# A change to a kernel

A Trainium2 kernel in raw Bass. Each change is traced through the code before it is run; then its result is given, and at the end why.

## The inputs

From the reference program:

~~~python
D_MODEL = 1024
BATCH = 1
SEQ = 512
DEPTH = 2
N_META = 16
D_MIX = D_MODEL
ATTN_WIDTH = D_MIX // 2
CONV_CH = D_MIX - ATTN_WIDTH
N_ATTN_HEADS = 4
V_HEAD_DIM = ATTN_WIDTH // N_ATTN_HEADS
HEAD_DIM = V_HEAD_DIM // 2
QK_WIDTH = N_ATTN_HEADS * 2 * HEAD_DIM
IN_WIDTH = 2 * QK_WIDTH + ATTN_WIDTH + 2 * CONV_CH
CONV_WIDTH = 31
D_FF = -(-8 * D_MODEL // (3 * 256)) * 256
ROPE_THETA = 10000.0
Q_BLOCK = 128
NORM_EPS = 1e-5
DEPTH_2 = 1
DN_HEADS = 8
DN_HEAD_DIM = 128
DN_W = DN_HEADS * DN_HEAD_DIM
DN_CONV = 4
DN_CHUNK = 64
NSA_HEADS = 16
NSA_GROUPS = 4
NSA_REP = NSA_HEADS // NSA_GROUPS
NSA_HEAD_DIM = 64
NSA_W = NSA_HEADS * NSA_HEAD_DIM
NSA_KV_W = NSA_GROUPS * NSA_HEAD_DIM
CMP_LEN = 32
CMP_STRIDE = 16
CMP_HIDDEN = 2 * NSA_HEAD_DIM
SLC_LEN = 64
SLC_TOPK = 8
WINDOW = 256
ATT_QBLK = 128
SLC_QBLK = 64
D_FF_2 = 4 * D_MODEL
IN_WIDTH_2 = 4 * DN_W + 2 * DN_HEADS + NSA_W + 6 * NSA_KV_W + 3 * NSA_HEADS + 2 * D_MODEL
EPS = 1e-6
NEG = -1e30
FORCE = 1e9
def setup_inputs(seed=0):
    out = dict(first_inputs(seed))
    for name, value in second_inputs(seed + 1).items():
        if name != "x":
            out[name + "_2"] = value
    return out
def setup_inputs(seed=0):
    import zlib
    import numpy as np
    out = dict(_drawn_inputs(seed))
    spreads = {}
    factors = {'b_glu': 3.426,
     'conv_ln_g': 3.503,
     'conv_ln_b': 3.98,
     'lam_q1': 3.204,
     'subln_g': 3.186,
     'norm_mix_2': 4.225,
     'dn_out_norm_2': 8.0,
     'nsa_q_norm_2': 26.397,
     'nsa_k_norm_cmp_2': 64.0,
     'nsa_k_norm_slc_2': 41.985,
     'nsa_k_norm_win_2': 43.698,
     'cmp_pos_k_2': 8.0,
     'cmp_pos_v_2': 28.416,
     'norm_mlp_2': 12.164,
     'norm2_g': 2.799}
    for name, (base, spread) in spreads.items():
        noise = np.random.default_rng([zlib.crc32(name.encode()), seed]).standard_normal(out[name].shape)
        drawn = base * np.exp(spread * noise) if base else spread * noise
        out[name] = __import__('jax').numpy.asarray(drawn.astype(out[name].dtype))
    for name, factor in factors.items():
        out[name] = (out[name] * factor).astype(out[name].dtype)
    return out
~~~

## The kernel

This version passes the check below. Parts that the changes do not touch are left out, as marked.

~~~python
import math
from contextlib import ExitStack
import numpy as np
import concourse.bass as bass
from concourse import mybir
F32 = mybir.dt.float32
F32R = mybir.dt.float32r
ALU = mybir.AluOpType
ACT = mybir.ActivationFunctionType
AX = mybir.AxisListType
ds = bass.ds
P = 128
D = 1024
KD = D // P
# ... lines 15 to 21 left out
DEPTH = 2
# ... lines 23 to 42 left out
def first_constants():
# ... lines 44 to 52 left out
    return {
# ... lines 54 to 59 left out
        "eps6": np.full((P, 1), 1e-6, np.float32),
# ... lines 61 to 82 left out
HG = 4
# ... lines 84 to 123 left out
def hybrid_blocks(nc, A, table1, table2, out):
# ... lines 125 to 127 left out
    with ExitStack() as ctx:
# ... lines 129 to 139 left out
        ident, rot, cos, sin, causal, eps5, eps6, lam_init, lam_rest = (
            const1[:, a:a + n] for a, n in tab1.values())
        ones = keep("ones", [P, 2])
# ... lines 143 to 152 left out
        rms = keep("rms", [P, 32])
        rstd = keep("rstd", [P, 32])
# ... lines 155 to 171 left out
        x_tok = put("x_tok", [P, 4, D], work)
        meta_tok = put("meta_tok", [N_META, D], work + 16 * D)
        rows_vec = put("rows_vec", [111, P], work + 20 * D)
        rows_conv = put("rows_conv", [TAPS * 4, DEPTH, P], work + 20 * D + 512)
        rows_dn = put("rows_dn", [P, P], work + 20 * D + 1536)
        rows_first = put("rows_first", [KD, P], work + 20 * D + 2048)
        first_sq = put("first_sq", [P, KD, T1], work + 20 * D + 3072)
# ... lines 179 to 243 left out
        mlp_sum = put("mlp_sum", [P, SEQ], tmp + 8192)
# ... lines 245 to 301 left out
        y_tok = put("y_tok", [P, NT2, D], tmp)
        x2_dram = nc.dram_tensor("x2_dram", (P, KD, SEQ), F32, kind="Internal").ap()
        gate_dram = nc.dram_tensor("gate_dram", (2 * KD, P, SEQ), F32, kind="Internal").ap()
        ps = ctx.enter_context(nc.psum_tensor("ps", [P, 8, 512], F32))
# ... lines 306 to 321 left out
        sq_ready = sem("sq_ready")
        sq_dve = sem("sq_dve")
        sums_done = sem("sums_done")
        rms_ready = sem("rms_ready")
        rstd_ready = sem("rstd_ready")
        rows_ready = sem("rows_ready")
# ... lines 328 to 463 left out
        Q0, M0, X0 = DEPTH * 26, 2 * DEPTH, DEPTH
# ... lines 465 to 497 left out
        def wide(x, shape, axis):
            return x.unsqueeze(axis).to_broadcast(shape)
# ... lines 500 to 538 left out
        VEC = {"norm1": 0, "norm2": 8, "a_bias": 16, "gate_bias": 20, "conv_b": 24, "ln_g": 28,
# ... lines 540 to 542 left out
        def _(sp):
# ... lines 544 to 548 left out
            sp.dma_start(x_tok[:, :, 512:D], x_rows[:, :, 512:D]).then_inc(setup_in, 16)
# ... lines 550 to 649 left out
        def _(pe):
# ... lines 651 to 655 left out
            def row_sums(idx):
                pe.wait_ge(sq_dve, idx + 1)
                for a, w in ((0, 512), (512, LAST)):
                    last = nc.tensor.matmul(ln_rows_at[:, a:a + w], ones[:, 0:1].to_broadcast([P, P]),
                                            square_sum[:, a:a + w], start=True, stop=True)
                last.then_inc(sums_done, 1)
            def spread(col, at, rows):
                for t in range(NT1):
                    p0, n = tok_tile(t)
                    last = nc.tensor.matmul(rows[:, p0:p0 + n], col[:, at + t:at + t + 1].to_broadcast([P, P]),
# ... lines 666 to 686 left out
            for pair in range(2):
                for l in range(DEPTH):
                    q, k = (vec_cols[0:64, LAM + 4 * pair + 2 * i + l:LAM + 4 * pair + 2 * i + l + 1] for i in range(2))
                    last = nc.tensor.matmul(ps[:, 7, P + 2 * pair + l:P + 2 * pair + l + 1], q.to_broadcast([64, P]), k,
                                            start=True, stop=True)
            last.then_inc(lam_step, 1)
            for l in range(DEPTH):
                first = l * PANELS_L
                def glu_pair(n, glu_at, hn_at, p=0, idx=None, adds=None, parts=HALVES):
                    for s in range(2):
# ... lines 697 to 710 left out
                        for j, oc, a, w, count in parts:
# ... lines 712 to 715 left out
                            if idx is not None and s and j >= 2:
                                pe.wait_ge(rms_ready, idx + 1)
# ... lines 718 to 724 left out
                def value_columns():
                    pe.wait_ge(gate_scaled, l * GLUS + 8)
                    pe.wait_ge(rstd_ready, l * 2 + 1)
                    for t in range(NT1):
                        p0, n = tok_tile(t)
                        last = nc.tensor.matmul(ps[0:n, 3, t:t + 1], rstd_rows[0:1, p0:p0 + n], ones[0:1, 0:1],
# ... lines 731 to 778 left out
                def conv_mean_rows():
                    pe.wait_ge(conv_done, l * 3 + 3)
                    pe.wait_ge(taps_added, l * GROUPS1 + GROUPS1)
                    for c in range(4):
                        for a, w in ((0, 512), (512, LAST)):
                            last = nc.tensor.matmul(ln_rows_at[:, a:a + w], ones[:, 0:1].to_broadcast([P, P]),
# ... lines 785 to 787 left out
                def conv_square_rows():
                    pe.wait_ge(ln_sq, l + 1)
                    pe.wait_ge(rope_done, l * KD + KD)
                    for a, w in ((0, 512), (512, LAST)):
                        last = nc.tensor.matmul(ln_rows_at[:, a:a + w], ones[:, 0:1].to_broadcast([P, P]),
# ... lines 793 to 893 left out
                def head_sums1(hd):
                    pe.wait_ge(sub_sq, l * 4 + (hd + 1))
                    for t in range(NT1):
                        c = NT1 * hd + t
                        last = nc.tensor.matmul(ps[:, 4, c:c + 1], sq[:, hd % 2, P * t:P * t + P], ones[:, 0:1],
                                                start=False, stop=True, skip_group_check=True)
                    last.then_inc(sub_stat, 1)
                def head_rows1(hd):
# ... lines 902 to 905 left out
                    spread(rstd, NT1 * hd, line[:, 1024 * (hd % 2):1024 * (hd % 2) + T1]).then_inc(sub_rows, 1)
# ... lines 907 to 959 left out
            def norm_sums(x, at):
                for t in range(NT2):
                    last = nc.tensor.matmul(ps[:, 6, at + t:at + t + 1], x[:, tile(t)], ones[:, 0:1], start=True, stop=True)
                return last
            def spread2(col, at, bank):
                for t in range(NT2):
                    last = nc.tensor.matmul(ps[:, bank, tile(t)], col[:, at + t:at + t + 1].to_broadcast([P, P]), ident,
                                            start=True, stop=True)
                return last
            def column_sums(c, at, bank=6):
                for t in range(NT2):
                    last = nc.tensor.matmul(ps[:, bank, at + t:at + t + 1], sq[:, c % 2, tile(t)], ones[:, 0:1],
# ... lines 972 to 977 left out
            pe.wait_ge(sq_dve, M0 + 1)
            norm_sums(square_sum[:, N_META:T1], 0)
            norm_sums(gained_sum[:, N_META:T1], NT2).then_inc(sums_done, 1)
            pe.wait_ge(rms_ready, M0 + 1)
            spread2(rstd, 12, 4).then_inc(rows_ready, 1)
            spread2(rstd, 8, 5).then_inc(rows_ready, 1)
            pe.wait_ge(w_split, N0 + 3)
            pe.wait_ge(ws_ready, 1)
            for k in range(KD):
                pe.wait_ge(hn_ready, (M0 + 1) * KD + k + 1)
# ... lines 988 to 1008 left out
            for c in range(24):
# ... lines 1010 to 1019 left out
                if c == 6:
# ... lines 1021 to 1024 left out
                    nc.tensor.matmul(ps[:, 6, 2 * NC:4 * NC], ones[:, 0:1].to_broadcast([P, P]), g_half.rearrange(flat),
# ... lines 1026 to 1190 left out
            def key_rows_of(m):
                if m >= 2:
                    pe.wait_ge(n_scaled, m - 1)
                for t in range(NT2):
                    for i in range(2):
                        c = 2 * (NT2 * m + t) + i
                        last = nc.tensor.matmul(ps[HD * i:HD * (i + 1), 4 + m % 2, tile(t)],
                                                n_rstd[:, c:c + 1].to_broadcast([P, HD]), ident, start=True, stop=True)
# ... lines 1199 to 1237 left out
            nc.tensor.matmul(ps[:, 5, 0:P], n_rstd[:, 96:97].to_broadcast([P, P]), ident, start=True, stop=True
# ... lines 1239 to 1337 left out
                    last = nc.tensor.matmul(out_sums()[:, tile(a)], vc[:, g, tile(a)], pc_t, start=False, stop=True,
                                            skip_group_check=True)
                last.then_inc(pv2_done, 1)
            def gate_fill(f, chunks):
                pn = PN_GATE + f // 2
                if chunks[0] == 0:
                    if f % 2 == 0:
                        pe.wait_ge(w_split, N0 + pn + 3)
                    if f:
                        pe.wait_ge(gate_copied, f)
                    else:
                        pe.wait_ge(nsa_copied, 24)
                for k in chunks:
                    last = product(ps[:, 7, :], pn % 2, k, f % 2, hx(hn_hi, k, 0, SEQ), hx(hn_lo, k, 0, SEQ),
                                   k == 0, k == KD - 1)
                if chunks[-1] == KD - 1:
                    last.then_inc(products_done, 1)
            value_fill(16)
            head_sums(11)
            pe.wait_ge(nsa_copied, 16)
            pe.wait_ge(n_scaled, 4)
            selected_scores(0)
            value_fill(17)
            value_fill(18)
            window_scores(0)
            for f in range(19, 24):
                value_fill(f)
            pe.wait_ge(nsa_copied, 24)
            for u in range(UNITS):
                if u + 1 < UNITS:
                    selected_scores(u + 1)
                selected_out(u)
                gate_fill(u, range(1, 2))
                window_out(u)
                gate_fill(u, range(4, KD))
            def first_mixed(chunks):
                for k in chunks:
                    pe.wait_ge(o_ready, k + 1)
                    for n in range(2):
                        last = product(ps[:, n, :], PN_MDN % 2, k, n, odn_hi[:, k, :], odn_lo[:, k, :], k == 0, k == KD - 1)
                        if k == KD - 1:
                            last.then_inc(products_done, 1)
            pe.wait_ge(w_split, N0 + PN_MDN + 3)
            first_mixed(range(KD))
            pe.wait_ge(gate_copied, UNITS)
            pe.wait_ge(o_taken, UNITS)
            pe.wait_ge(p_t_ready, len(turn_no))
            for m, (pn, hi, lo) in enumerate(((PN_MDN, odn_hi, odn_lo), (PN_MNS, nq_hi, nq_lo))):
                for c in range(0 if m else 2, KD):
                    if c % 2 == 0:
                        pe.wait_ge(w_split, N0 + pn + c // 2 + 3)
                    if c == 0:
                        pe.wait_ge(o_ready, KD * m + KD)
                    if m:
                        pe.wait_ge(merged_part, c + 1)
                    fill(c, (pn + c // 2) % 2, c % 2, hi.rearrange(flat), lo.rearrange(flat))
            pe.wait_ge(merged_part, 16)
            for f in range(KD):
                if f % 2 == 0:
                    pe.wait_ge(w_split, N0 + PN_WO + f // 2 + 3)
                for k in range(KD):
                    if f == 0:
                        pe.wait_ge(merged_ready, k + 1)
                    last = product(ps[:, f, :], f // 2 % 2, k, f % 2, hx(hn_hi, k, 0, SEQ), hx(hn_lo, k, 0, SEQ),
# ... lines 1402 to 1410 stand in the diff
                for f in range(2):
                    last = product(ps[:, f, :], 0, k, f, hx(hn_hi, k, 0, SEQ), hx(hn_lo, k, 0, SEQ), k == 0, k == KD - 1)
                    if k == KD - 1:
                        last.then_inc(products_done, 1)
            pe.wait_ge(w_split, N0 + PN_UP[0] + 4)
            for f in range(2, 4):
                pe.wait_ge(relu_sq_ready, f + 1)
                fill(f, 1, f % 2, hn_hi, hn_lo)
            for part in range(2):
                with pe.Fori(1 - part, 4) as i:
                    for f in range(4):
                        if f % 2 == 0:
                            pe.wait_ge(w_split, i * 2 + (N0 + PN_UP[part] + f // 2 + 3))
                        if part:
                            pe.wait_ge(x2_added, KD + f + 1)
                        pe.wait_ge(relu_sq_ready, i * 4 + (16 * part + f + 1))
                        fill(f, f // 2, f % 2, hn_hi, hn_lo)
                def down(slot, kf, c, kk, first=False):
                    w0 = D * kk + P * c
                    x_hi = f_hi[:, kf, :].rearrange(flat)
                    x_lo = f_lo[:, kf, :].rearrange(flat)
                    for j, (w, x) in enumerate(((whi, x_hi), (whi, x_lo), (wlo, x_hi))):
                        last = nc.tensor.matmul(ps[:, c, :], w[:, slot, w0:w0 + P], x,
                                                start=(first and j == 0), stop=False, skip_group_check=True)
                    return last
                if part:
                    pe.wait_ge(x2_added, 2 * KD)
                first_panel = N0 + PN_DN[part]
                pe.wait_ge(f_ready, 16 * part + 4 + 2)
                pe.wait_ge(w_split, first_panel + 3)
                for kk in range(2):
                    for c in (4, 5, 6, 7, 0, 1, 2, 3):
                        if kk == 0 and c < 4:
                            pe.wait_ge(relu_sq_ready, 16 * part + 16 + c + 1)
                        last = down(0, slice(kk, kk + 1), c, kk, kk == 0)
                last.then_inc(products_done, 1)
                pe.wait_ge(w_split, first_panel + 4)
                for kk in range(2):
                    for c in range(KD):
                        last = down(1, slice(2 + kk, 3 + kk), c, kk)
                last.then_inc(products_done, 1)
                pe.wait_ge(f_ready, 16 * part + 16 + 2)
                with pe.Fori(1, 3) as i:
                    for s in range(2):
                        pe.wait_ge(w_split, i * 2 + (first_panel + s + 3))
                        for kk in range(2):
                            for c in range(KD):
                                last = down(s, ds(i * 4 + (2 * s + kk), 1), c, kk)
                        last.then_inc(products_done, 1)
                pe.wait_ge(w_split, first_panel + 6 + 3)
                for kk in range(2):
                    for c in range(KD):
                        last = down(0, slice(12 + kk, 13 + kk), c, kk)
                last.then_inc(products_done, 1)
                def turned_back(c):
                    pe.wait_ge(x2_added, 2 * KD + c + 1)
                    for t in range(NT2):
                        last = nc.tensor.transpose(ps[:, c, tile(t)], x2[:, c, tile(t)], ident)
                    last.then_inc(y_turned, 1)
                pe.wait_ge(w_split, first_panel + 7 + 3)
                for c in range(KD):
                    for kk in range(2):
                        last = down(1, slice(14 + kk, 15 + kk), c, kk)
                    last.then_inc(products_done, 1)
# ... lines 1475 to 1479 left out
        def _(act):
# ... lines 1481 to 1513 left out
            def norm(idx):
                nc.scalar.preload_act_table_set("natural_log_exp_and_others")
                act.wait_ge(sums_done, idx + 1)
                nc.scalar.activation(rstd_rows, ln_rows_at, ACT.Ln, bias=eps5, scale=1.0 / D).then_inc(rms_ready, 1)
                act.drain()
                nc.scalar.activation(rstd_rows, rstd_rows, ACT.Exp, scale=-0.5).then_inc(rstd_ready, 1)
            upper(0, 0, None)
            for c in range(KD):
# ... lines 1522 to 1525 left out
                if c == 5:
                    act.wait_ge(lam_step, 1)
                    nc.scalar.activation(lam_exp, ps[:, 7, P:P + 2 * DEPTH], ACT.Exp).then_inc(lam_step, 1)
# ... lines 1529 to 1540 left out
            for l in range(DEPTH):
# ... lines 1542 to 1544 left out
                nc.scalar.preload_act_table(ACT.Sigmoid)
                def tap_products(j):
# ... lines 1547 to 1553 left out
                    for m in range(GROUP):
                        tap = EARLY + GROUP * i + m
                        last = nc.scalar.activation(tap_prod[:, m, :], z[:, 0, tap:tap + T1], ACT.Copy,
                                                    scale=lay_conv[:, 4 * tap:4 * tap + 1])
                    last.then_inc(taps_ready, 1)
                for p in range(2):
                    for j in range(4):
                        act.wait_ge(gate_scaled, l * GLUS + (4 * p + j + 1))
                        nc.scalar.activation(glu_gate[:, j, :], glu_gate[:, j, :], ACT.Sigmoid,
                                             bias=lay[:, VEC["gate_bias"] + 2 * p + j // 2:][:, 0:1]
                                             ).then_inc(gate_act, 1)
                    upper(use0 + (p + 1), 0, ev + (EV_GLU + 8 * p + 4))
                    if p == 1:
                        act.wait_ge(v_cols, l * 2 + 1)
                        nc.scalar.copy(rstd[:, 0:4], ps[:, 3, 0:4])
                        nc.scalar.copy(rstd[0:LAST, 4:5], ps[0:LAST, 3, 4:5])
# ... lines 1570 to 1573 left out
                for j in range(2):
                    for t in range(NT1):
                        n = tok_tile(t)[1]
                        act.wait_ge(products_done, ev + (EV_V + f + 1))
                        nc.scalar.activation(v_tok[0:n, t, PW * j:PW * (j + 1)], ps[0:n, qkv_bank(f), 0:PW], ACT.Copy,
                                             scale=rstd[0:n, t:t + 1]).then_inc(qkv_copied, 1)
# ... lines 1580 to 1582 left out
                for j in range(4):
                    for oc in range(2):
                        for half in range(2):
                            act.wait_ge(products_done, ev + (EV_V + f + 1))
                            nc.scalar.activation(qk_raw[:, 4 * (j % 2) + 2 * (j // 2) + oc, HALF * half:HALF * (half + 1)],
                                                 ps[:, qkv_bank(f), 0:HALF], ACT.Copy, scale=1.0 if j % 2 else 0.125
# ... lines 1589 to 1592 left out
                def exponentials(u):
# ... lines 1594 to 1600 left out
                    for c in range(2):
                        top = neg_top[:, u % 2, c:c + 1]
                        if u == TAIL:
                            nc.scalar.activation(probs4[:, 0, c, 0:512], s[:, c, :], ACT.Exp, bias=top,
                                                 accum_out=tail_mass[:, 0, c:c + 1])
                            last = nc.scalar.activation(probs4[:, 0, c, 512:T1], ps[:, 6, LAST * c:LAST * (c + 1)], ACT.Exp,
                                                        bias=top, accum_out=tail_mass[:, 1, c:c + 1])
                        else:
                            at = NT1 * hd + t
                            last = nc.scalar.activation(probs4[:, u % 2, c, 0:P * (t + 1)], s[:, c, :], ACT.Exp, bias=top,
# ... lines 1611 to 1633 left out
                nc.scalar.preload_act_table_set("natural_log_exp_and_others")
                exponentials(0)
                for u in range(UNITS1):
# ... lines 1637 to 1641 left out
                    if u == 0:
                        act.wait_ge(ln_mean_rows, l + 1)
                        nc.scalar.activation(mean_sb, ln_rows_at, ACT.Copy, scale=1.0 / 512).then_inc(ln_mean_copied, 1)
                    if u == 6:
                        act.wait_ge(ln_stat, l + 1)
                        nc.scalar.activation(ln_rows_at, ln_rows_at, ACT.Ln, bias=eps5, scale=1.0 / 512)
                        act.drain()
                        nc.scalar.activation(ln_rows_at, ln_rows_at, ACT.Exp, scale=-0.5).then_inc(ln_rms, 1)
                    if u == 8:
                        for c in range(4):
                            act.wait_ge(ln_t, l * 4 + (c + 1))
                            nc.scalar.activation(conv[:, c * T1:(c + 1) * T1], conv[:, c * T1:(c + 1) * T1], ACT.Silu,
                                                 bias=lay[:, VEC["ln_b"] + c:][:, 0:1],
                                                 scale=lay[:, VEC["ln_g"] + c:][:, 0:1]).then_inc(ln_silu, 1)
# ... lines 1656 to 1663 left out
                nc.scalar.preload_act_table(ACT.Sqrt)
                act.wait_ge(sub_stat, l * 4 + 4)
                nc.scalar.activation(rms[:, 0:4 * NT1], ps[:, 4, 0:4 * NT1], ACT.Sqrt, scale=1.0 / P).then_inc(sub_rms, 1)
# ... lines 1667 to 1674 left out
                nc.scalar.preload_act_table(ACT.Silu)
# ... lines 1676 to 1715 left out
            nc.scalar.preload_act_table(ACT.Sqrt)
            act.wait_ge(rstd_ready, M0 + 1)
            nc.scalar.activation(rstd[:, 8:16], rstd[:, 0:8], ACT.Sqrt).then_inc(rms_ready, 1)
            split2((M0 + 1) * KD)
            def small_steps(c):
# ... lines 1721 to 1728 left out
                if c == 3:
                    nc.scalar.preload_act_table_set("natural_log_exp_and_others")
                    nc.scalar.activation(a_exp[:, 0, :], head_rows[:, 0, :], ACT.Exp)
                    act.wait_ge(a_abs_ready, 1)
                    nc.scalar.activation(a_ln.rearrange(flat), a_abs.rearrange(flat), ACT.Exp, scale=-1.0)
                    act.drain()
                    nc.scalar.activation(a_ln.rearrange(flat), a_ln.rearrange(flat), ACT.Ln, bias=ones[:, 0:1]
# ... lines 1736 to 1742 left out
            def token_rows(c):
# ... lines 1744 to 1746 left out
                if c >= 16:
                    for t in range(NT2):
                        last = nc.scalar.activation(v_tok2[:, t, hh, :], rows[:, t, :], ACT.Copy,
                                                    scale=beta[:, t, hh:hh + 1])
# ... lines 1751 to 1757 left out
            for c in range(24):
# ... lines 1759 to 1771 left out
                if c == 18:
                    nc.scalar.activation(key_ln.rearrange(flat), sq_k.rearrange(flat), ACT.Ln, bias=eps6
                                         ).then_inc(key_ln_ready, 1)
                if c == 20:
                    nc.scalar.preload_act_table_set("natural_log_exp_and_others")
                    act.wait_ge(cols1_ready, 1)
                    nc.scalar.activation(w_col.rearrange(flat), g_w.rearrange(flat), ACT.Exp)
                    nc.scalar.activation(ke_col.rearrange(flat), g_e.rearrange(flat), ACT.Exp)
                    nc.scalar.activation(row_b.rearrange(flat), key_ln.rearrange(flat), ACT.Exp, scale=-0.5)
                    for ch in range(2):
                        nc.scalar.activation(q_col.rearrange(flat)[half_rows(1 - ch), :],
                                             g_cum.rearrange(flat)[half_rows(ch), :], ACT.Exp)
                    nc.scalar.activation(g_last.rearrange("p c t h -> p (c t h)"), ps[:, 6, 2 * NC:4 * NC], ACT.Exp)
                    act.drain().then_inc(col_exps, 1)
            swish(23)
            def decay_exp(t):
                act.wait_ge(dec_ready, t + 1)
                nc.scalar.activation(decay, decay, ACT.Exp).then_inc(dexp_done, 1)
            nc.scalar.preload_act_table_set("natural_log_exp_and_others")
# ... lines 1791 to 1801 left out
            def values_out(k, t, ch, g):
# ... lines 1803 to 1807 left out
                for j in range(HG):
                    last = nc.scalar.activation(o_scaled[r, k % 2, j, :], ps[other, piece_bank(k), tile(j)], ACT.Copy,
                                                scale=q_col[other, t, HG * g + j:HG * g + j + 1])
# ... lines 1811 to 1820 left out
            def out_roots(n, t0, t1):
                nc.scalar.preload_act_table(ACT.Sqrt)
                act.wait_ge(o_var, n)
                nc.scalar.activation(o_inv[:, t0:t1, :], o_inv[:, t0:t1, :], ACT.Sqrt).then_inc(o_rms, 1)
# ... lines 1825 to 1845 left out
            nc.scalar.preload_act_table(ACT.Silu)
# ... lines 1847 to 1867 left out
            def gelu(n):
# ... lines 1869 to 1871 left out
                nc.scalar.activation(c_gelu[:, 0:GROUPS * N_CMP], ps[:, 7, 0:GROUPS * N_CMP], ACT.Gelu_apprx_tanh,
                                     bias=pos_sum)
                act.drain().then_inc(gelu_ready, 1)
            def head_rms(a, b):
                nc.scalar.activation(n_rms[:, a:b], ps[:, 6, a:b], ACT.Sqrt, bias=eps6, scale=1.0 / HD)
            def exponentials(u, part):
                slot, (_, t) = u % 2, units[u]
                act.wait_ge(tops_ready, 3 * u + part + 1)
                if part == 2:
                    p = p_cmp[slot][:, :, 0:N_CMP]
                    nc.scalar.activation(p, p, ACT.Exp)
                else:
                    i, p, w = ((B_SLC, p_slc[slot], P * (t + 1)), (B_WIN, p_win[slot], P * min(t + 1, 3)))[part]
                    for r in range(REP):
                        nc.scalar.activation(p[:, r, 0:w], p[:, r, 0:w], ACT.Exp, bias=s_neg[:, slot, i, r:r + 1],
                                             scale=head_col(q_rstd, u, r), accum_out=s_mass[:, slot, i, r:r + 1])
# ... lines 1888 to 1930 left out
                if f == 19:
                    exponentials(0, 0)
                if f == 21:
                    exponentials(0, 1)
                    exponentials(0, 2)
            def turned_copy(key, dst, src):
                j = turn_no[key]
                act.wait_ge(p_turned, j + 1)
                if j >= 2:
                    act.wait_ge(pv2_done, j - 1)
                nc.scalar.copy(dst, src(4 + j % 2)).then_inc(p_t_ready, 1)
            def block_copies(u, kind, n):
                for b in range(n):
                    turned_copy((kind, u, b), p_t[:, turn_no[kind, u, b] % 2, :], lambda bank: ps[:, bank, :])
            def out_copy(u):
                g, t = units[u]
                act.wait_ge(pv2_done, turn_no["cmp", u, 0] + 1)
                nc.scalar.copy(nq[:, 2 * g:2 * g + 2, tile(t)], out_sums().rearrange("p (a n) -> p a n", a=2)
                               ).then_inc(o_taken, 1)
            def dn_upper(chunks):
                act.wait_ge(win_scored, REP * UNITS)
                for c in chunks:
                    nc.scalar.copy(odn_hi[:, c, :], qkv[:, 16 + c, :]).then_inc(o_hi_ready, 1)
            for u in range(UNITS):
                t = units[u][1]
                block_copies(u, "slc", t + 1)
                if u + 1 < UNITS:
                    exponentials(u + 1, 0)
                if u == UNITS - 1:
                    dn_upper(range(0, 4))
                block_copies(u, "win", min(t + 1, 3))
                turned_copy(("cmp", u, 0), pc_t, lambda bank: ps[:, bank, 0:P])
                if u + 1 < UNITS:
                    exponentials(u + 1, 1)
                    out_copy(u)
                    exponentials(u + 1, 2)
                else:
                    out_copy(u)
                    dn_upper(range(4, KD))
                if u % 2 == 0 and u:
                    follow(PN_GATE + u // 2 - 1, EV_GATE + u)
            def split_out(dst, src):
                for c in range(KD):
                    nc.scalar.copy(dst[:, c, :], src(c)).then_inc(o_hi_ready, 1)
            follow(PN_GATE + 7, EV_GATE + UNITS)
            act.drain()
            split_out(nq_hi, lambda c: nq[:, c, :])
            act.wait_ge(gates_moved[0], 16 * (UNITS // 2 + 1))
            for c in range(KD):
                nc.scalar.activation(merged[:, c, :], merged[:, c, :], ACT.Sigmoid).then_inc(sig_ready, 1)
                if c % 4 == 3:
                    follow(PN_MDN + c // 4, EV_MDN + c // 2 + 1)
            act.wait_ge(gates_moved[1], 16 * (UNITS // 2 + 1))
            for c in range(KD):
                nc.scalar.activation(sig2[:, c, :], sig2[:, c, :], ACT.Sigmoid).then_inc(sig_ready, 1)
                if c % 4 == 3:
                    follow(PN_MDN + 2 + c // 4, EV_MDN + 4 + c // 2 + 1)
            for c in range(KD):
                act.wait_ge(merged_part, KD + c + 1)
                nc.scalar.copy(hx(hn_hi, c, 0, SEQ), merged[:, c, :]).then_inc(merged_hi, 1)
                if c % 2:
                    follow(PN_MNS + c // 2, EV_MNS + c + 1)
            for f in range(KD):
                act.wait_ge(x2_added, f + 1)
# ... lines 1995 to 2003 stand in the diff
                    for f in range(4):
                        e = i * 4 + (E0 + EV_UP[part] + f + 1)
                        act.wait_ge(products_done, e)
                        act.wait_ge(relu_sq_ready, i * 4 + (16 * part + f + 3))
                        nc.scalar.activation(relu[:, f % 2, :], ps[:, f, :], ACT.Relu).then_inc(relu_ready, 1)
                        if f % 2:
                            upper(i + (N0 + PN_UP[part] + 2) // 2, f // 2, e)
                if part == 0:
                    with act.Fori(0, 3) as i:
                        for s in range(2):
                            upper(i + (N0 + PN_DN[0] + 2) // 2, s, i * 2 + (E0 + EV_DN[0] + s + 1))
                    for s in range(2):
                        upper(3 + (N0 + PN_DN[0] + 2) // 2, s, E0 + EV_DN[0] + (7, 15)[s])
                else:
                    with act.Fori(0, 3) as i:
                        for s in range(2):
                            upper(i + (N0 + PN_DN[1] + 2) // 2, s, i * 2 + (E0 + EV_DN[1] + s + 1))
            for c in range(KD):
                act.wait_ge(y_turned, c + 1)
                nc.scalar.copy(y_tok[:, :, P * c:P * (c + 1)], ps[:, c, :].rearrange("p (t n) -> p t n", t=NT2)
                               ).then_inc(y_copied, 1)
        @block.vector
        def _(dve):
            def gain(at, c, gains, used=True):
                if c >= 4 or used:
                    dve.wait_ge(hn_ready, at + (c - 3))
                nc.vector.tensor_scalar(gained[:, c % 4, :], h[:, c, :], gains(c), None, ALU.mult).then_inc(t_ready, 1)
            def add_square(at, c, acc, squares=lambda c: sq[:, c % 2, 0:T1], again=False):
                if c:
                    dve.drain()
                dve.wait_ge(sq_ready, at + (c + 1))
                x = squares(c)
                if c == 0:
                    nc.vector.tensor_copy(acc, x)
                    if again:
                        nc.vector.tensor_copy(gained_sum, gained_sq[:, 0, :])
                else:
                    if again:
                        nc.vector.tensor_tensor(gained_sum, gained_sum, gained_sq[:, c % 2, :], ALU.add)
                    last = nc.vector.tensor_tensor(square_sum if c == KD - 1 else acc, acc, x, ALU.add)
                    if c == KD - 1:
                        last.then_inc(sq_dve, 1)
            def by_rows(out, x, half):
                return nc.vector.tensor_tensor(out, x, rstd_rows[:, HALF * half:HALF * (half + 1)], ALU.mult)
            nc.vector.memset(ones, 1.0)
            nc.vector.memset(sq, 0.0)
            nc.vector.memset(diff, 0.0)
            nc.vector.memset(q_tail, 0.0)
            nc.vector.memset(mass, 1.0)
            for x in (hn_hi, hn_lo):
                nc.vector.memset(x[:, KD * T1:].bitcast(F32), 0.0)
            dve.wait_ge(x_turned, 1)
            nc.vector.tensor_copy(h[:, :, 0:N_META],
                                  ps[:, 6, 0:N_META * KD].rearrange("p (c n) -> p c n", c=KD))
            nc.vector.tensor_copy(vec_cols[:, 0:KD], ps[:, 6, 504:512])
            dve.drain().then_inc(h_copied, 1)
            for c in range(4):
                dve.wait_ge(x_turned, c + 2)
                x, g = ps[:, 4 + c % 2, :], vec_cols[:, c:c + 1]
                nc.vector.tensor_scalar(gained[:, c, 0:N_META], h[:, c, 0:N_META], g, None, ALU.mult)
                nc.vector.tensor_scalar(gained[:, c, N_META:T1], x, g, None, ALU.mult)
                nc.vector.tensor_copy(h[:, c, N_META:T1], x).then_inc(h_copied, 1)
                dve.drain().then_inc(t_ready, 1)
            for c in range(4, KD):
# ... lines 2068 to 2086 left out
            for l in range(DEPTH):
# ... lines 2088 to 2119 left out
                def scaled_gate(p, j):
                    dve.wait_ge(rstd_ready, l * 2 + 1)
# ... lines 2122 to 2188 left out
                def difference(u):
# ... lines 2190 to 2193 left out
                    if u == TAIL:
                        nc.vector.tensor_tensor(weight, tail_mass[:, 0, :], tail_mass[:, 1, :], ALU.add)
                        dve.drain()
                        nc.vector.reciprocal(ratio, weight)
# ... lines 2198 to 2206 left out
                    nc.vector.reciprocal(weight[:, slot:slot + 1], mass[:, 1, at:at + 1])
# ... lines 2208 to 2247 left out
                nc.vector.reciprocal(rstd[:, 0:4 * NT1], rms[:, 0:4 * NT1]).then_inc(sub_rstd, 1)
# ... lines 2249 to 2269 left out
                for part, n in enumerate(FC):
                    with dve.Fori(0, n // 2) as i:
                        e = ev + EV_FF[part] + i * 8
                        for j, oc, a, w, count in ff_parts(l):
                            dve.wait_ge(rstd_ready, l * 2 + 2)
# ... lines 2275 to 2314 left out
            dve.wait_ge(sums_done, M0 + 1)
            nc.vector.tensor_scalar(rms[:, 0:4], ps[:, 6, 0:4], 1.0 / D, 1e-5, ALU.mult, ALU.add)
            dve.drain()
            nc.vector.reciprocal(rstd[:, 0:4], rms[:, 0:4])
            dve.drain()
            nc.vector.scalar_tensor_tensor(rms[:, 4:8], ps[:, 6, 4:8], 1.0 / D, rstd[:, 0:4], ALU.mult, ALU.mult)
            dve.drain()
            nc.vector.tensor_scalar(rms[:, 8:12], rms[:, 4:8], 1e-6, None, ALU.add)
            dve.drain()
            nc.vector.reciprocal(rms[:, 12:16], rms[:, 8:12])
            dve.drain()
            nc.vector.tensor_tensor(rstd[:, 4:8], rstd[:, 0:4], rms[:, 12:16], ALU.mult).then_inc(rstd_ready, 1)
            dve.wait_ge(hn_ready, (M0 + 1) * KD)
            dve.wait_ge(rows_ready, 1)
            for c in range(KD):
                scaled2((M0 + 1) * KD, c, h[:, c, N_META:T1], mix_cols[:, c:c + 1], ps[:, 4, :])
                if c == 1:
                    dve.wait_ge(rows_ready, 2)
# ... lines 2333 to 2358 left out
            dve.wait_ge(hn_ready, (M0 + 2) * KD)
# ... lines 2360 to 2447 left out
            def out_normed(n, t0, t1):
                dve.wait_ge(o_rms, n)
                nc.vector.reciprocal(o_inv[:, t0:t1, :], o_inv[:, t0:t1, :])
# ... lines 2451 to 2496 left out
            nc.vector.reciprocal(n_rstd[:, 96:97], n_rms[:, 96:97]).then_inc(n_rstd_ready, 1)
            nc.vector.reciprocal(n_rstd[:, 0:32], n_rms[:, 0:32]).then_inc(n_rstd_ready, 1)
# ... lines 2499 to 2511 left out
            nc.vector.reciprocal(n_rstd[:, 32:96], n_rms[:, 32:96])
# ... lines 2513 to 2553 left out
                nc.vector.tensor_reduce(s_neg[:, slot, B_CMP, :], cmp[:, :, 0:N_CMP], AX.X, ALU.max, negate=True)
                dve.drain()
                nc.vector.tensor_tensor(cmp[:, :, 0:N_CMP], cmp[:, :, 0:N_CMP], wide(s_neg[:, slot, B_CMP, :], [P, REP, N_CMP], 2),
                                        ALU.add).then_inc(tops_ready, 1)
            def weigh(u, branch):
                slot, (g, t) = u % 2, units[u]
                step = {B_SLC: 1, B_WIN: 2, B_CMP: 3}[branch]
                factor, mass_of = s_weight[:, branch, :], s_mass[:, slot, branch, :]
                dve.wait_ge(exps_done, 3 * u + step)
                if branch == B_CMP:
                    nc.vector.reduce_sum(mass_of, p_cmp[slot][:, :, 0:N_CMP], AX.X)
                    dve.drain()
                nc.vector.reciprocal(factor, mass_of)
                dve.drain()
                own = gates[:, t, 3 * REP * g:3 * REP * (g + 1)].rearrange("p (r i) -> p i r", i=3)
                nc.vector.tensor_tensor(factor, factor, own[:, branch, :], ALU.mult)
                dve.drain()
                if branch == B_CMP:
                    if t == 0:
                        nc.vector.tensor_scalar(factor, factor, valid[:, 0:1], None, ALU.mult)
                        dve.drain()
                    p = p_cmp[slot][:, :, 0:N_CMP]
                    nc.vector.tensor_tensor(p, p, wide(factor, [P, REP, N_CMP], 2), ALU.mult).then_inc(p_weighed, 1)
                    return
                p, w = (p_slc[slot], P * (t + 1)) if branch == B_SLC else (p_win[slot], P * min(t + 1, 3))
                for r in range(REP):
                    last = nc.vector.tensor_scalar(p[:, r, 0:w], p[:, r, 0:w], s_weight[:, branch, r:r + 1], None, ALU.mult)
                last.then_inc(p_weighed, 1)
            def gate_copy(f):
                dve.wait_ge(products_done, E0 + EV_GATE + f + 1)
                if f >= 2:
                    dve.wait_ge(gates_moved[f % 2], 16 * (f // 2))
                nc.vector.tensor_copy(gate_out[:, f % 2, :], ps[:, 7, :]).then_inc(gate_copied, 1)
            selected_in(0)
            window_in(0)
            weigh(0, B_SLC)
            for u in range(UNITS):
                weigh(u, B_WIN)
                weigh(u, B_CMP)
                if u:
                    gate_copy(u - 1)
                if u + 1 < UNITS:
                    selected_in(u + 1)
                    window_in(u + 1)
                    weigh(u + 1, B_SLC)
            gate_copy(UNITS - 1)
            for c in range(KD):
                dve.wait_ge(products_done, E0 + EV_MDN + c + 1)
                dve.wait_ge(sig_ready, c + 1)
                nc.vector.tensor_tensor(merged[:, c, :], merged[:, c, :], ps[:, c, :], ALU.mult).then_inc(merged_part, 1)
            for c in range(KD):
                dve.wait_ge(products_done, E0 + EV_MNS + c + 1)
                dve.wait_ge(sig_ready, KD + c + 1)
                nc.vector.tensor_tensor(sig2[:, c, :], sig2[:, c, :], ps[:, c, :], ALU.mult)
                dve.drain()
                nc.vector.tensor_tensor(merged[:, c, :], merged[:, c, :], sig2[:, c, :], ALU.add).then_inc(merged_part, 1)
            dve.wait_ge(x2_moved, 32)
            def mlp_square(c):
                acc = ps[:, 0, :]
                dve.wait_ge(sq_ready, (M0 + 1) * KD + c + 1)
                if c == 0:
                    nc.vector.tensor_copy(acc, sq[:, 0, 0:SEQ])
                elif c < KD - 1:
                    nc.vector.tensor_tensor(acc, acc, sq[:, c % 2, 0:SEQ], ALU.add)
# ... lines 2618 to 2634 stand in the diff
            nc.vector.memset(slope4, 0.0).then_inc(relu_sq_ready, 4)
            for part in range(2):
                with dve.Fori(0, 4) as i:
                    for f in range(4):
                        dve.wait_ge(relu_ready, i * 4 + (16 * part + f + 1))
                        dve.wait_ge(f_ready, i * 4 + (16 * part + f + 1))
                        if part:
                            dve.wait_ge(products_done, E0 + EV_DN[0] + 15)
                        u = relu_sq[:, f % 2, :]
                        nc.vector.scalar_tensor_tensor(u, ps[:, f, :], 0.0, relu[:, f % 2, :], ALU.max, ALU.mult
                                                       ).then_inc(relu_sq_ready, 1)
                        dve.drain()
                        nc.vector.tensor_copy(f_hi[:, ds(i * 4 + f, 1), :].rearrange(flat), u).then_inc(f_hi_ready, 1)
                for c in range(KD):
                    dve.wait_ge(products_done, E0 + EV_DN[part] + 7 + c + 1)
                    nc.vector.tensor_tensor(x2[:, c, :], x2[:, c, :], ps[:, c, :], ALU.add).then_inc(x2_added, 1)
                dve.drain()
        @block.gpsimd
        def _(pool):
            def lower(n, slot):
                pool.wait_ge(w_hi, n + 1)
                for half in range(2):
                    part = slice(PANEL // 2 * half, PANEL // 2 * (half + 1))
                    last = nc.gpsimd.tensor_tensor(wlo[:, slot, part], wraw[:, slot, part],
                                                   whi[:, slot, part].bitcast(F32), ALU.subtract)
                last.then_inc(w_split, 1)
            def chunk_rest(at, c):
                pool.wait_ge(hi_ready, at + (c + 1))
                nc.gpsimd.tensor_tensor(hn(hn_lo, c, 0, T1), gained[:, c % 4, :], hn(hn_hi, c, 0, T1).bitcast(F32),
                                        ALU.subtract).then_inc(hn_ready, 1)
            nc.gpsimd.memset(tail_top, 0.0).then_inc(w_split, 2)
            nc.gpsimd.memset(neg_top, 0.0).then_inc(ff_ready, 4)
            lower(0, 0)
            for c in range(KD):
                chunk_rest(0, c)
            lower(1, 1)
            for l in range(DEPTH):
                first = l * PANELS_L
                acc = conv[:, 0:T1]
                def rope_products(m):
                    pool.wait_ge(qkv_copied, l * 26 + rot_from[m])
                    if m >= 2:
                        pool.wait_ge(rope_done, l * KD + (m - 1))
                    nc.gpsimd.tensor_tensor(rope_a[:, m % 2, :], qk_raw[:, rot_chunks[m], :], cos_r, ALU.mult
                                            ).then_inc(rope_a_ready, 1)
                for j in range(10):
                    if j == 6:
                        pool.wait_ge(rstd_ready, l * 2 + 1)
                        pool.wait_ge(glu_used, l * GLUS + 8)
                        for dst, src in ((cos_r, cos), (sin_r, sin)):
                            nc.gpsimd.tensor_tensor(dst, src, rstd_rows, ALU.mult)
                        pool.drain()
                    if j == 9:
                        for m in range(2, 6):
                            rope_products(m)
                    lower(first + (j + 2), j % 2)
                    if j == 2:
                        pool.wait_ge(glu_used, l * GLUS + 5)
                    if 2 <= j < 2 + GROUPS1:
                        pool.wait_ge(taps_ready, l * GROUPS1 + (j - 1))
                        for i in range(GROUP):
                            last = nc.gpsimd.tensor_tensor(acc, acc, tap_prod[:, i, :], ALU.add)
                            if i < GROUP - 1:
                                pool.drain()
# ... lines 2699 to 2770 left out
            pool.wait_ge(sums_done, M0 + 1)
            pool.wait_ge(ws_hi_ready, 1)
            nc.gpsimd.tensor_tensor(ws_lo, w_small.rearrange(flat), ws_hi.bitcast(F32), ALU.subtract).then_inc(ws_ready, 1)
            norm2(M0 + 1)
# ... lines 2775 to 2837 left out
            norm2(M0 + 2)
# ... lines 2839 to 2856 left out
def kernel(**inputs):
# ... lines 2858 to 2865 left out
    out = nc.dram_tensor("out", (1, SEQ, D), F32, kind="ExternalOutput").ap()
# ... lines 2867 to 2869 left out
~~~

## The check

Each version is built for the chip and then run in the instruction-level simulator with its race detector on. The run must end, and the outputs must be finite and agree with the reference within bounds. A version can fail by a data race, a semaphore race, a deadlock, NaN or inf, wrong values, a read of memory that it has not written, or a refusal by the build. The simulator fills memory that was never written with NaN and refuses most reads of bytes that still belong to an earlier tile. The race detector takes semaphore waits and drains, with what follows from them, as order. Queue order serves between TensorE's matmuls and transposes, except in the row-tile case below; on another engine it does not order a compute instruction's write after an earlier compute instruction's read, whatever the distance. It also counts as data races, when nothing orders them, two engines on one PSUM bank and 32-partition quadrant, reads included; two matmuls from different row tiles of one tiling mode into one bank and quadrant; and two Pool instructions in which different Q7 cores both read or both write the same 16 partitions, the cores being counted from each operand's start partition. A wait on an engine's compute instruction covers its earlier compute instructions. Most reads of SBUF or PSUM bytes last written under another tensor's name are refused, padding included.

## Change 1, to the kernel above

~~~diff
--- before.py
+++ after.py
@@ -1402,9 +1402,7 @@
                                    k == 0, k == KD - 1)
                 last.then_inc(products_done, 1)
             pe.wait_ge(sq_dve, M0 + 2)
-            norm_sums(mlp_sum, 0).then_inc(sums_done, 1)
-            pe.wait_ge(rms_ready, M0 + 2)
-            spread2(rstd, 8, 4).then_inc(rows_ready, 1)
+            nc.tensor.matmul(ps[:, 4, :], ones[:, 0:1].to_broadcast([P, P]), mlp_sum, start=True, stop=True).then_inc(sums_done, 1)
             pe.wait_ge(w_split, N0 + PN_UP[0] + 3)
             for k in range(KD):
                 pe.wait_ge(hn_ready, (M0 + 2) * KD + k + 1)
@@ -1995,9 +1993,11 @@
                 nc.scalar.activation(sq[:, f % 2, 0:SEQ], x2[:, f, :], ACT.Square).then_inc(sq_ready, 1)
                 if f % 2:
                     follow(PN_WO + f // 2, EV_WO + f + 1)
-            nc.scalar.preload_act_table(ACT.Sqrt)
-            act.wait_ge(rstd_ready, M0 + 2)
-            nc.scalar.activation(rstd[:, 8:12], rstd[:, 0:4], ACT.Sqrt).then_inc(rms_ready, 1)
+            nc.scalar.preload_act_table_set("natural_log_exp_and_others")
+            act.wait_ge(sums_done, M0 + 2)
+            nc.scalar.activation(ps[:, 4, :], ps[:, 4, :], ACT.Ln, bias=eps6, scale=1.0 / D)
+            act.drain()
+            nc.scalar.activation(ps[:, 4, :], ps[:, 4, :], ACT.Exp, scale=-0.5).then_inc(rows_ready, 1)
             split2((M0 + 2) * KD)
             for part in range(2):
                 with act.Fori(0, 4) as i:
@@ -2618,17 +2618,16 @@
                 else:
                     nc.vector.tensor_tensor(mlp_sum, acc, sq[:, c % 2, 0:SEQ], ALU.add).then_inc(sq_dve, 1)
             for f in range(KD):
+                if f == KD - 1:
+                    dve.drain()
+                    mlp_square(f - 1)
                 dve.wait_ge(products_done, E0 + EV_WO + f + 1)
                 nc.vector.tensor_tensor(x2[:, f, :], x2[:, f, :], ps[:, f, :], ALU.add).then_inc(x2_added, 1)
                 dve.drain()
-                if f:
+                if f and f < KD - 1:
                     mlp_square(f - 1)
             dve.drain()
             mlp_square(KD - 1)
-            dve.wait_ge(sums_done, M0 + 2)
-            nc.vector.tensor_scalar(rms[:, 0:4], ps[:, 6, 0:4], 1.0 / D, 1e-6, ALU.mult, ALU.add)
-            dve.drain()
-            nc.vector.reciprocal(rstd[:, 0:4], rms[:, 0:4]).then_inc(rstd_ready, 1)
             dve.wait_ge(rows_ready, 3)
             for c in range(KD):
                 scaled2((M0 + 2) * KD, c, x2[:, c, :], col(NORM_MLP + c), ps[:, 4, :])
~~~

### Trace

1. The hunks, in order.
 - PE: the column sums of `mlp_sum` (into bank 6), the wait on `rms_ready` at M0+2 and `spread2(rstd, 8, 4)` become one matmul of broadcast ones with `mlp_sum` into `ps[:, 4, :]`. It increments `sums_done`. PE's third `rows_ready` increment goes.
 - ACT: the Sqrt table, the wait on `rstd_ready`, the root of `rstd[:, 0:4]` and the `rms_ready` increment become a wait on `sums_done`, then Ln and Exp in place on bank 4. Exp increments `rows_ready`.
 - DVE loop: `mlp_square(6)` moves ahead of the x2 add of f = 7, behind a new drain.
 - DVE tail: the `sums_done` wait, the reads of bank 6, the writes of `rms` and `rstd`, and the `rstd_ready` increment go.

2. Operands of the new matmul. The stationary operand is `ones[:, 0:1].to_broadcast([P, P])`, and the moving one is `mlp_sum`, [128, 512] F32. The output is 128 partitions by 512 fp32, which is 2 KiB, one whole bank. `row_sums` uses the same broadcast form against 512 columns of `square_sum`. `start=True` clears and overwrites bank 4, so old contents do not matter. Every output row m holds the sum over the partitions of column n, so all 128 rows carry the token's total. That is the layout that `scaled2(..., ps[:, 4, :])` takes.

3. Is `mlp_sum` complete when PE reads it? `pe.wait_ge(sq_dve, M0 + 2)` stays. The increment is on `tensor_tensor(mlp_sum, acc, sq[...], ALU.add).then_inc(sq_dve, 1)` at c = 7. All 512 columns are written by that one instruction, under the name `mlp_sum`. The read is ordered and written.

4. Is bank 4 free when PE writes it? Bank 4 held the output product of f = 4. DVE read it in the x2 add of f = 4, which is earlier on DVE than the `sq_dve` increment, and a wait on an instruction covers the earlier ones. PE's own writes there are in queue order. ACT's squares read `x2` in SBUF, so no other engine is on bank 4 then. Closed by the same wait.

5. ACT on bank 4. With DEPTH = 2, M0 = 4. Norms 0 to 3 bring `sums_done` to 4, the mixing norm to 5, and the new matmul to 6. `act.wait_ge(sums_done, M0 + 2)` is a wait for 6, so Ln reads after the matmul. Exp reads what Ln wrote; `act.drain()` stands between them. Both write fp32 in PSUM, which the Trainium skill's PSUM page allows ScalarE. The bias `eps6` is a [P, 1] constant filled with 1e-6, already a bias for `key_ln`. Does an engine run into bank 4 meanwhile? PE goes on to `w_split` and then waits `hn_ready` at (M0+2)*KD+1, which needs the scaled chunks, hence `rows_ready`. Its next products go to banks 0 and 1. DVE waits on `rows_ready` 3. No conflict.

6. The value. Ln(sum/1024 + 1e-6) followed by Exp(-0.5 ·) is (mean + eps)^(-1/2). The old path computed mean + 1e-6, its reciprocal, then the root: the same quantity. The sum of squares is nonnegative and eps keeps the Ln argument positive, so no NaN arises. The Trainium skill gives Exp a measured error up to 165 ULP, about 2e-5 relative, and the first part's norms use this Ln/Exp form already. This norm feeds only the last MLP, after every top-k selection, so such an error is not magnified by a discrete choice.

7. The activation table. Does the set hold both functions? The Trainium skill says `natural_log_exp_and_others` has exp and ln, and that cheap functions such as relu and copy appear in every set. The Relu in the `Fori` loops and the copies that follow are therefore served.

8. `rows_ready` changes producer. Counts 1 and 2 come from PE's two `spread2` calls of the mixing norm; count 3 now comes from ACT. Can 3 be met otherwise, or can ACT's increment land before the wait for 2? Only three increments are printed. ACT's follows `sums_done` = 6, which follows the DVE's `sq_dve` for the MLP, which comes after DVE passed `dve.wait_ge(rows_ready, 2)` on its own queue. PE's two increments also precede its new matmul. One order only.

9. The semaphores dropped. `rms_ready` and `rstd_ready` lose their last increments. The printed waits at M0+2 on both are removed with them: PE's on `rms_ready` and ACT's on `rstd_ready`. The waits at M0+1 remain with their increments. The removed DVE wait on `sums_done` guarded DVE's read of bank 6, which goes with it; `dve.wait_ge(rows_ready, 3)` guards DVE's reads of bank 4, since 3 follows Exp, Ln and the matmul.

10. DVE loop by hand, with accumulator `acc = ps[:, 0, :]`.
 - f = 0: x2 add of chunk 0, `x2_added` 1, drain, no square.
 - f = 1: add, drain, `mlp_square(0)` copies into bank 0.
 - f = 4: add, drain, `mlp_square(3)`.
 - f = 6: add, `x2_added` 7, drain, `mlp_square(5)`, since 6 < 7.
 - f = 7: drain, `mlp_square(6)`, wait for product 8, add, `x2_added` 8, drain; the later condition is false. After the loop: drain, `mlp_square(7)`.
 Chunks 0 to 7 are each taken once. The read of `acc` in `mlp_square(6)` after the write in `mlp_square(5)` is closed by the new drain, and the one in `mlp_square(7)` by the drains after the add.

11. Does the move make a cycle? `mlp_square(6)` needs the seventh square, for which ACT waits on `x2_added` 7, raised in iteration 6. ACT passes `follow(PN_WO + 2, EV_WO + 6)` first, with an event argument for product 6; the body of `follow` is left out. PE's f = 7 products wait on weights but not on DVE in the printed lines. No printed wait on the way to `mlp_square(6)` needs x2 add 7, so there is no cycle.

12. Reuse of the two `sq` slots. ACT's square 7 writes slot 1 after `x2_added` 8, by which point `mlp_square(5)`, the slot's last reader, is earlier on DVE. Square 6 writes slot 0 after `x2_added` 7, past `mlp_square(4)`. The move puts `mlp_square(6)` before `x2_added` 8, which only strengthens the order.

13. Bank 0 while `mlp_square(6)` runs. PE may be filling bank 7 for f = 7, a different bank. PE's next write to bank 0 comes after `hn_ready`, thus after `sq_dve`. No collision. `mlp_square` has one PSUM input and one SBUF input, legal for VectorE.

14. Later overwriters. `down` writes bank 4 only after PE has waited for all eight `hn_ready` counts, each following a `scaled2` read of bank 4. `y_tok` covers `mlp_sum` at tmp + 8192, but ACT writes it only after `y_turned`, long after the matmul.

15. Weighing. No fault is found. The riskiest new access is ACT's in-place Ln and Exp on bank 4, between PE's write and DVE's reads; it is closed by `act.wait_ge(sums_done, M0 + 2)`, the drain, and `dve.wait_ge(rows_ready, 3)`. The early `mlp_square(6)` is closed by the new drain. The version should pass, with residual doubt on left-out lines such as `follow` and `scaled2`.

Verdict before the run: it passes the check (chance of passing: 92 in 100).

### Result

The version passed the check.

## Why change 1 passed

A near version failed with a data race:

~~~text
RaceCondition: Single-core race (core 0)
READ(ps) without proper synchronization with prior op WRITE(ps) which is DVE instruction #1967, but this READ is only synchronized with DVE instructions through #1966.
Prior Instruction I-19932 : DVE TensorTensor wait:S[sq_ready]>=46 out=[dt.float32@ps_set:[[4096, 128], [1, 512]]] in=[dt.float32@ps_set:[[4096, 128], [1, 512]], dt.float32@sq_67_set+640:[[1280, 128], [1, 512]]] op=AluOpType.add 
Current Instruction I-19934 : DVE TensorTensor wait:S[sq_ready]>=47 out=[dt.float32@ps_set:[[4096, 128], [1, 512]]] in=[dt.float32@ps_set:[[4096, 128], [1, 512]], dt.float32@sq_67_set:[[1280, 128], [1, 512]]] op=AluOpType.add 
~~~

From that version to this one:

~~~diff
--- before.py
+++ after.py
@@ -2620,4 +2620,5 @@
             for f in range(KD):
                 if f == KD - 1:
+                    dve.drain()
                     mlp_square(f - 1)
                 dve.wait_ge(products_done, E0 + EV_WO + f + 1)
~~~

The tightest place is the accumulator `acc = ps[:, 0, :]` on the vector engine. In the last trip, `mlp_square(f - 1)` now runs before the x2 add of f = 7. In the trip f = 6 the order is x2 add, `dve.drain()`, then `mlp_square(5)`, which ends by writing bank 0. The next vector instruction to touch memory is `mlp_square(6)`, which reads bank 0. The drain of trip 6 stands before that write, not after it, so the added `dve.drain()` under `if f == KD - 1:` is the only order between the two.

The near version lacks only that line. Its message names two DVE TensorTensor adds on `ps`, waiting `sq_ready` for 46 and 47. With (M0 + 1) * KD + c + 1 = 41 + c, these are c = 5 and c = 6. The read is "only synchronized with DVE instructions through #1966", while the write is #1967.

The rule comes from the check and the message: queue position on this engine does not count as order for a read after a write.

The new PSUM path holds through `act.wait_ge(sums_done, M0 + 2)`, the drain between Ln and Exp, and `dve.wait_ge(rows_ready, 3)`.

On a chip. No chip run of this version is shown, and a pass in the simulator leaves that open.

The trace in hindsight. The forecast was right. Step 10 decided it: it ran the trips by hand and closed the read of `acc` in `mlp_square(6)` with "the new drain", which is exactly the line whose absence raised the race.

Recounted: M0 = 4, `sums_done` 6, `rows_ready` 3, chunks 0 to 7 each squared once. 

Step 11 rested partly on the left-out body of `follow`, and steps 2, 5, 13 and 14 on the left-out body of `scaled2`. The pass settles for the simulator that no cycle or missing wait hid there.

To carry over. When an accumulation step on VectorE is moved past the instruction and drain that used to separate it from the previous step, check that a drain, or a wait that covers the earlier write of the accumulator, still stands between that write and the next read of it.
